# A change to a kernel

A Trainium2 kernel in raw Bass for eight cores. Each change is traced through the code before it is run; then its result is given, and at the end why.

## The inputs

From the reference program:

~~~python
D_MODEL = 1024
BATCH = 16
SEQ = 256
DEPTH = 2
DEC_BATCH = 4
DEC_SEQ = 1024
PAST_LEN = 512
GRID_W = 64
MIX_WIDTH = 1024
MLA_HEADS = 4
NOPE_DIM = 128
ROPE_DIM = 64
V_DIM = 128
QK_DIM = NOPE_DIM + ROPE_DIM
MLA_WIDTH = MLA_HEADS * V_DIM
Q_LORA = 384
KV_LORA = 256
POOL_GROUPS = 4
POOL_GROUP_DIM = 64
POOL_WIDTH = POOL_GROUPS * POOL_GROUP_DIM
POOL_WINDOWS = (2, 4, 8, 16)
CONV_WIDTH = 256
CONV_K = 3
IN_SPLITS = (Q_LORA, KV_LORA, ROPE_DIM, MLA_WIDTH, POOL_WIDTH, POOL_WIDTH,
             CONV_WIDTH, CONV_WIDTH, CONV_WIDTH, CONV_WIDTH)
IN_WIDTH = sum(IN_SPLITS)
ROPE_BASE = 10000.0
AXIS_DIM = ROPE_DIM // 2
Q_BLOCK = 128
ATTN_SCALE = QK_DIM ** -0.5
EPS = 1e-6
def setup_inputs(seed: int = 0) -> dict:
    key = jax.random.key(seed)
    ks = jax.random.split(key, 24)
    f32 = jnp.float32
    nrm = lambda k, s, sc: jax.random.normal(k, s, f32) * sc
    gain = lambda k, s: 1.0 + 0.1 * jax.random.normal(k, s, f32)
    return {
        "x_prompt": nrm(ks[0], (BATCH, SEQ, D_MODEL), 1.0),
        "x_sample": nrm(ks[1], (DEC_BATCH, DEC_SEQ, D_MODEL), 1.0),
        "cache_ckv": nrm(ks[2], (DEC_BATCH, DEPTH, PAST_LEN, KV_LORA), 1.0),
        "cache_krope": nrm(ks[3], (DEC_BATCH, DEPTH, PAST_LEN, ROPE_DIM), 1.0),
        "c": nrm(ks[4], (DEC_BATCH, D_MODEL), 1.0),
        "c_ctx": nrm(ks[5], (D_MODEL,), 1.0),
        "w_mod": nrm(ks[6], (DEPTH, D_MODEL, 3 * D_MODEL), 0.5 * D_MODEL ** -0.5),
        "b_mod": nrm(ks[7], (DEPTH, 3 * D_MODEL), 0.02),
        "g_norm": gain(ks[8], (DEPTH, D_MODEL)),
        "w_in": nrm(ks[9], (DEPTH, D_MODEL, IN_WIDTH), D_MODEL ** -0.5),
        "g_q": gain(ks[10], (DEPTH, Q_LORA)),
        "w_uq": nrm(ks[11], (DEPTH, Q_LORA, MLA_HEADS * QK_DIM), Q_LORA ** -0.5),
        "g_kv": gain(ks[12], (DEPTH, KV_LORA)),
        "w_ukv": nrm(ks[13], (DEPTH, KV_LORA, MLA_HEADS * (NOPE_DIM + V_DIM)), KV_LORA ** -0.5),
        "pool_w": nrm(ks[14], (DEPTH, POOL_GROUPS, POOL_GROUP_DIM, POOL_GROUP_DIM), POOL_GROUP_DIM ** -0.5),
        "pool_s": gain(ks[15], (DEPTH, POOL_WIDTH)),
        "conv_w": nrm(ks[16], (DEPTH, CONV_K, CONV_WIDTH), CONV_K ** -0.5),
        "w_out": nrm(ks[17], (DEPTH, MIX_WIDTH, D_MODEL), MIX_WIDTH ** -0.5),
        "g_final": gain(ks[18], (D_MODEL,)),
    }
~~~

## The kernel

This version passes the check below. Parts that the changes do not touch are left out, as marked.

~~~python
import contextlib
import numpy as np
import concourse.bass as bass
import concourse.mybir as mybir
from concourse.bass_utils import run_bass_kernel_spmd
F32 = mybir.dt.float32
BF = mybir.dt.bfloat16
AF = mybir.ActivationFunctionType
ALU = mybir.AluOpType
D = 1024
T = 1024
NKEY = 1536
DEPTH = 2
IN_W = 2816
ATTN_SCALE = 192 ** -0.5
EPS = 1e-6
BIG = 1.0e30
# ... lines 18 to 25 stand in the diff
]
CHUNK = {(kind, idx): (li, col - c0, w) for li, (c0, w, chunks) in enumerate(WIN_LOADS) for kind, idx, col in chunks}
BIAS = {chunk: i for i, chunk in enumerate(c for c in CHUNK if c[0] != "px")}
# ... lines 29 to 31 left out
GATE_ROW = {"gm": 0, "gp": 4, "gc": 6}
W_CONV, W_SQ, W_PX, W_CKV, W_KR, W_RS, W_ROPE, W_ALL = 0, 3088, 5648, 6672, 8720, 9744, 11792, 12816
# ... lines 34 to 43 left out
def all_pieces():
    return [p for l in range(DEPTH) for p in mod_pieces(l)]
OPENING = [("cq", 0, 0), ("cq", 0, 1), ("cq", 1, 0), ("cq", 1, 1), ("cq", 2, 0), ("cq", 2, 1), ("ckv", 0, 0)]
# ... lines 47 to 66 stand in the diff
        prep.append(("qn" if i % 2 == 0 else "qr", h, half))
        if i % 2 == 1:
            prep.append(("kn", i // 4, 1 + i // 2 % 2))
        if i % 4 == 3:
            prep.append(("pool", 0, i // 4))
    conv = []
    n = 0
    for li in (3, 4, 5):
        if l == 0:
            steps.append(("bias", (li,)))
        for kind, idx, _ in WIN_LOADS[li][2]:
            for half in range(2):
                if kind == "cc" and idx == 1 and half == 0:
                    steps += conv
                    conv = []
# ... lines 82 to 90 stand in the diff
    late = [("pooly", 0, 0), ("pooly", 0, 1)] + [("pool", 1, g) for g in range(4)] + [("pooly", 1, 0), ("pooly", 1, 1)]
    late = prep + late
    for kt in range(12):
        steps.append(("v", kt))
# ... lines 95 to 123 left out
        self.made, self.count, self.passed = {}, {}, {}
    def sig(self, sem, *names, by=1):
        self.count[sem] = self.count.get(sem, 0) + by
        for n in names:
            self.made[n] = (sem, self.count[sem])
        return self.sems[sem] if self.known else self.sems["any"]
    def at(self, eng, *names):
        if not self.known:
            return [(self.sems["any"], 1)]
        best = {}
        for n in names:
            if n is not None:
                sem, v = self.known[n]
                best[sem] = max(best.get(sem, 0), v)
        out = []
        for sem, v in best.items():
            if self.passed.get((eng, sem), 0) < v:
                self.passed[(eng, sem)] = v
                out.append((self.sems[sem], v))
        return out
class Banks:
    def __init__(self):
        self.of, self.held, self.turn = {}, {}, 0
    def take(self, tile, n=8, bank=None):
        if bank is None:
            bank = self.turn % n
            self.turn += 1
        before = self.held.get(bank)
        self.held[bank] = tile
        self.of[tile] = bank
        return bank, (None if before is None else ("free", before))
def build_once(known, names):
# ... lines 156 to 170 left out
    with contextlib.ExitStack() as stack:
        def sb(name, shape, dt):
            return stack.enter_context(nc.sbuf_tensor(name, list(shape), dt))
        xT = sb("xT_s", (128, 8, T), F32)
        hT = sb("hT", (128, 8, T), BF)
        mixT = sb("mixT", (128, 8, T), BF)
        ring = [sb("ring%d" % i, (128, 4096), BF) for i in range(3)]
        work = sb("work", (128, W_ALL), F32)
# ... lines 179 to 184 left out
        pwpad = [sb("pwpad%d" % i, (128, 4, 128), BF) for i in range(DEPTH)]
        cs = sb("cs_s", (128, T), F32)
# ... lines 187 to 189 left out
        ones = sb("ones", (128, 128), BF)
# ... lines 191 to 199 left out
        scb = sb("scb", (128, 8), BF)
# ... lines 201 to 203 left out
        bias = sb("bias", (128, len(BIAS)), F32)
        modT = sb("modT", (128, DEPTH, 24), F32)
        gs = sb("gs", (128, DEPTH, 8), F32)
# ... lines 207 to 216 left out
        pxtok = work[:, W_PX:W_PX + 1024].bitcast(BF)
        ckvT = work[:, W_CKV:W_CKV + 2048].rearrange("p (a b) -> p a b", a=2)
        krT = work[0:64, W_KR:W_KR + 1024]
        pooledT = work[64:128, W_KR:W_KR + 1024].bitcast(BF).rearrange("p (a b) -> p a b", a=4)
        rs = [work[:, W_RS + i * 1024:W_RS + (i + 1) * 1024] for i in range(2)]
# ... lines 222 to 225 left out
        probT = [work[:, W_CKV + i * 1536:W_CKV + (i + 1) * 1536].bitcast(BF).rearrange("p (k q) -> p k q", k=12)
                 for i in range(3)]
        recT = [work[:, W_ROPE + i * 256:W_ROPE + (i + 1) * 256] for i in range(2)]
        gateR = [work[:, W_ROPE + 512 + i * 256:W_ROPE + 512 + (i + 1) * 256] for i in range(2)]
# ... lines 230 to 235 stand in the diff
                 [ring[win_slot(l, 5)][:, i * 1024:(i + 1) * 1024] for i in range(4)] for l in range(DEPTH)]
        xnb = [work[:, W_CKV + i * 512:W_CKV + (i + 1) * 512] for i in range(4)]
        psS = [stack.enter_context(nc.psum_tensor("psS%d" % i, [128, 1536], F32)) for i in range(2)]
        psO = [stack.enter_context(nc.psum_tensor("psO%d" % i, [128, 512], F32)) for i in range(2)]
        psG = [psS[i][:, c * 512:(c + 1) * 512] for i in range(2) for c in range(3)] + [psO[0][:, :], psO[1][:, :]]
        sems = {n: stack.enter_context(nc.semaphore("s_" + n)) for n in names}
        m = Marks(known, sems)
        sig, at = m.sig, m.at
        banks = Banks()
        def hsl(half):
            return slice(half * 512, (half + 1) * 512)
        block = stack.enter_context(nc.Block())
        @block.tensor
        def _(e):
# ... lines 250 to 261 left out
                tiles = [("st", 0, half) for half in range(2)]
# ... lines 263 to 272 left out
            def first_scale(k):
                tile = ("scale", k)
                b, free = banks.take(tile, bank=7)
                for s, v in at("pe", free, ("wmod", 0, 8 + k), "scb"):
                    e.wait_ge(s, v)
                for kk in range(8):
                    ins = e.matmul(psG[b][:, 0:1], mscale[k][:, kk * 128:(kk + 1) * 128], scb[:, kk:kk + 1],
                                   start=(kk == 0), stop=(kk == 7))
# ... lines 281 to 299 stand in the diff
                for li in loads:
                    for s, v in at("pe", ("win", 0, li)):
                        e.wait_ge(s, v)
                    slot, w = ring[win_slot(0, li)], WIN_LOADS[li][1]
                    for kind, idx, _ in WIN_LOADS[li][2]:
# ... lines 305 to 310 left out
                                ins = e.matmul(psG[b][:, n:n + 1], slot[:, k * w + off:k * w + off + 128],
                                               shiftb[:, k:k + 1], start=(k == 0), stop=(k == 7))
# ... lines 313 to 321 stand in the diff
                        if k == 0:
                            _, free = banks.take((kind, 0, idx, half), bank=i)
# ... lines 324 to 328 left out
                            e.wait_ge(s, v)
                        ins = e.matmul(psG[i], slot[:, k * w + off:k * w + off + 128], hT[:, k, hsl(half)],
# ... lines 331 to 337 stand in the diff
                b, free = banks.take(("late",))
                for s, v in at("pe", free, "scb"):
# ... lines 340 to 347 left out
            def ramp_piece(l, i):
                if i == 0:
                    _, free = banks.take(("ramp", l), bank=7)
# ... lines 351 to 369 left out
            def win(l, kind, idx, half):
                li, off, w = CHUNK[kind, idx]
# ... lines 372 to 378 stand in the diff
                for k in range(8):
                    for s, v in at("pe", ("h", l, k, half)):
                        e.wait_ge(s, v)
                    ins = e.matmul(psG[b], slot[:, k * w + off:k * w + off + 128], hT[:, k, hsl(half)],
                                   start=(k == 0), stop=(k == 7))
                ins.then_inc(sig("pe_win", (kind, l, idx, half), ("win used", l, li)), 1)
            def win_together(l, half):
                slot, w = ring[win_slot(l, 0)], WIN_LOADS[0][1]
                frees = [banks.take(("cq", l, idx, half)) for idx in range(3)]
                for k in range(8):
                    for idx in range(3):
# ... lines 390 to 397 left out
                        if k == 7:
                            ins.then_inc(sig("pe_win", ("cq", l, idx, half), ("win used", l, 0)), 1)
            def px(l, jp):
# ... lines 401 to 456 left out
            def stage(l):
                for step in stage_steps(l):
# ... lines 459 to 477 left out
                        mod_piece(step[1:])
                    elif step[0] == "shift":
# ... lines 480 to 487 stand in the diff
                _, h, t = unit(u)
                for c in range(3):
                    b, free = banks.take(("S", l, u, c), bank=3 * (u % 2) + c)
                    for s, v in at("pe", free, ("kn out", l, h, c), ("qn out", l, h, t // 4)):
# ... lines 492 to 510 left out
            def values(l, p):
                _, h, _ = unit(2 * p)
# ... lines 513 to 555 left out
            def attention(l):
# ... lines 557 to 584 left out
                else:
                    for q in (2, 3):
                        for oc in range(8):
                            last_wout(q, oc)
                            if oc == 3:
# ... lines 590 to 597 stand in the diff
                attention(l)
        @block.scalar
        def _(e):
            def rstd(tile, half, nfeat, out, name, free=None):
                b = banks.of[tile]
                for s, v in at("act", tile, "eps", free):
                    e.wait_ge(s, v)
                e.activation(out=out[:, hsl(half)], in_=psG[b], func=AF.Ln, scale=1.0 / nfeat,
                             bias=epsT[:, 0:1]).then_inc(sig("a_rs", ("free", tile), ("ln", name, half)), 1)
                for s, v in at("act", ("ln", name, half)):
                    e.wait_ge(s, v)
                e.activation(out=out[:, hsl(half)], in_=out[:, hsl(half)], func=AF.Exp,
                             scale=-0.5).then_inc(sig("a_rs", ("rs", name, half)), 1)
# ... lines 611 to 621 left out
            def last_rstd(q):
                tile = ("st", DEPTH, "q", q)
# ... lines 624 to 626 left out
                e.activation(out=out, in_=psG[banks.of[tile]][:, 0:256], func=AF.Ln, scale=1.0 / D,
                             bias=epsT[:, 0:1]).then_inc(sig("a_rs", ("free", tile), ("ln", "last", q)), 1)
                for s, v in at("act", ("ln", "last", q)):
                    e.wait_ge(s, v)
                e.activation(out=out, in_=out, func=AF.Exp, scale=-0.5).then_inc(sig("a_rs", ("rs", "last", q)), 1)
            def modulate(l, c, half):
# ... lines 633 to 635 left out
                e.activation(out=hT[:, c, hsl(half)], in_=xnb[c % 4], func=AF.Identity, scale=gs[:, l, c:c + 1],
                             bias=modT[:, l, c:c + 1]).then_inc(sig("a_h", ("h", l, c, half)), 1)
            def latent_square(l, kind, idx, half):
                shift = bias[:, BIAS[kind, idx]:BIAS[kind, idx] + 1] if l == 0 else 0.0
                if kind == "cq":
# ... lines 641 to 643 left out
                    e.activation(out=sqs[:, idx, hsl(half)], in_=cqT[idx][:, hsl(half)], func=AF.Square,
                                 bias=shift).then_inc(sig("a_win", ("cqsq", l, idx, half)), 1)
                else:
                    for s, v in at("act", ("ckv out", l, idx, half) if l else ("ckv raw", idx, half),
                                   None if l else ("bias", kind, idx)):
# ... lines 649 to 660 stand in the diff
                        shift = bias[:, BIAS[kind, idx]:BIAS[kind, idx] + 1] if l == 0 else 0.0
                        if kind in ("cq", "ckv"):
# ... lines 663 to 673 stand in the diff
                                e.wait_ge(s, v)
# ... lines 675 to 683 stand in the diff
                        for s, v in at("act", name, ("S", l - 1, NU - 1) if l else None):
                            e.wait_ge(s, v)
                        e.activation(out=knT[h][:, kb * 512:(kb + 1) * 512], in_=psG[banks.of[name]],
                                     func=AF.Copy).then_inc(sig("a_kn", ("free", name), ("kn out", l, h, kb)), 1)
                    elif step[0] == "pool":
                        _, jh, g = step
# ... lines 690 to 692 left out
                        e.activation(out=pooledT[:, g, :], in_=psG[banks.of[name]][0:64, :], func=AF.Copy).then_inc(
# ... lines 694 to 749 left out
            e.activation(out=scb[:], in_=small["cvec"][:], func=AF.Silu).then_inc(sig("a_scb", "scb"), 1)
            for s, v in at("act", "eps"):
                e.wait_ge(s, v)
            e.activation(out=warm[:], in_=epsT[:], func=AF.Ln).then_inc(sig("a_scb"), 1)
            for c in range(8):
                square(0, c, 0)
# ... lines 756 to 761 stand in the diff
        @block.vector
        def _(e):
            roped = []
            def first_scale(k):
                name = ("scale", k)
                for s, v in at("dve", name, "b1"):
                    e.wait_ge(s, v)
                e.scalar_tensor_tensor(out=gs[:, 0, k:k + 1], in0=psG[7][:, 0:1], scalar=b1[:, k:k + 1],
                                       in1=small["g_normT"][:, 0, k:k + 1], op0=ALU.add, op1=ALU.mult).then_inc(
                    sig("d_mod", ("free", name), ("gs", 0, k)), 1)
            def first_shift():
# ... lines 773 to 775 left out
                e.tensor_tensor(out=shiftb[:, :], in0=psG[banks.of[name]][:, 0:8], in1=small["b_modT"][:, 0, 0:8],
                                op=ALU.add).then_inc(sig("d_mod", ("free", name), "shiftb"), 1)
            def col_bias(loads):
                name = ("bias", loads)
                ps = psG[banks.of[name]]
                made = [(kind, idx) for li in loads for kind, idx, _ in WIN_LOADS[li][2] if kind != "px"]
# ... lines 782 to 788 stand in the diff
                e.tensor_copy(out=bias[:, c0:c0 + len(made)], in_=ps[:, 0:len(made)]).then_inc(
                    sig("d_bias", ("free", name), *[("bias",) + chunk for chunk in made]), 1)
            def latent_shift():
                for kind, idx in (("cq", 0), ("cq", 1), ("cq", 2), ("ckv", 0), ("ckv", 1)):
                    out = cqT[idx] if kind == "cq" else ckvT[:, idx, :]
                    i = BIAS[kind, idx]
                    for s, v in at("dve", ("bias", kind, idx), (kind + " raw", idx, 1), (kind + "sq", 0, idx, 0),
                                   (kind + "sq", 0, idx, 1)):
# ... lines 797 to 802 stand in the diff
                e.tensor_tensor(out=modT[:, 1, 8:16], in0=psG[banks.of["late",]][:, 0:8], in1=small["b_modT"][:, 1, 8:16],
                                op=ALU.add).then_inc(sig("d_mod", ("free", ("late",)), ("modT", 1, 15)), 1)
                scales(1)
            def mod_piece(piece):
# ... lines 807 to 810 left out
                e.tensor_tensor(out=modT[:, l, j:j + 1], in0=psG[banks.of[name]][:, 0:1], in1=small["b_modT"][:, l, j:j + 1],
                                op=ALU.add).then_inc(sig("d_mod", ("free", name), ("modT", l, j)), 1)
            def scales(l):
                for s, v in at("dve", ("modT", l, 15)):
# ... lines 815 to 827 stand in the diff
                    else:
                        e.scalar_tensor_tensor(out=out1, in0=ps[rows, :], scalar=shift[rows, :], in1=cs[rows, hsl(half)],
                                               op0=ALU.add, op1=ALU.mult).then_inc(
                            sig("d_rope", made + (name,), *free), 1)
                for s, v in at("dve", made + ("b",)):
                    e.wait_ge(s, v)
                e.tensor_tensor(out=out, in0=ropeA, in1=ropeB, op=ALU.add).then_inc(sig("d_rope", made), 1)
            def rope_key(l, half):
                tile = ("kr", l, 0, half)
# ... lines 837 to 843 stand in the diff
                              in_=krT[:, hsl(half)]).then_inc(sig("d_win", ("kr bf", l, half)), 1)
            def win(l, kind, idx, half):
                tile = (kind, l, idx, half)
                if kind in GATE_ROW or kind == "cc":
# ... lines 848 to 850 left out
                ps = psG[banks.of[tile]]
                if kind == "cq":
                    for s, v in at("dve", ("exp", l - 1, NU - 1) if l else None):
                        e.wait_ge(s, v)
                    e.tensor_copy(out=cqT[idx][:, hsl(half)], in_=ps).then_inc(
                        sig("d_win", ("free", tile), ("cq out", l, idx, half) if l else ("cq raw", idx, half)), 1)
                elif kind == "ckv":
                    for s, v in at("dve", ("h", l, 7, 1) if l else None):
# ... lines 859 to 864 stand in the diff
                    for s, v in at("dve", ("cqn", l, 2), ("conv", l, 0) if idx else None, None if l else ("bias", kind, idx)):
                        e.wait_ge(s, v)
                    made = ("free", tile), ("cb out", l, idx, half)
                    if l == 0:
                        i = BIAS[kind, idx]
                        e.tensor_scalar(out=cbT[:, hsl(half)], in0=ps, scalar1=bias[:, i:i + 1], scalar2=None,
                                        op0=ALU.add).then_inc(sig("d_win", *made), 1)
                    else:
                        e.tensor_copy(out=cbT[:, hsl(half)], in_=ps).then_inc(sig("d_win", *made), 1)
                elif kind == "ch":
# ... lines 875 to 878 left out
                    made = ("free", tile), ("z", l, idx, half)
                    if l == 0:
                        i = BIAS[kind, idx]
                        e.scalar_tensor_tensor(out=z, in0=ps, scalar=bias[:, i:i + 1], in1=acc[:, hsl(half)],
                                               op0=ALU.add, op1=ALU.mult).then_inc(sig("d_win", *made), 1)
                    else:
                        e.tensor_tensor(out=z, in0=ps, in1=acc[:, hsl(half)], op=ALU.mult).then_inc(sig("d_win", *made), 1)
            def norms(l):
# ... lines 887 to 934 left out
            def small_tile(l, tile):
# ... lines 936 to 941 left out
                if kind == "pooly":
                    _, half, c = tile
# ... lines 944 to 948 left out
                elif kind == "qn":
                    _, h, half = tile
                    for s, v in at("dve", ("S", l - 1, NU - 1) if l else None):
                        e.wait_ge(s, v)
                    e.tensor_copy(out=qnT[h][:, hsl(half)], in_=ps).then_inc(
                        sig("d_small", ("free", name), ("qn out", l, h, half)), 1)
                else:
                    _, h, half = tile
# ... lines 957 to 959 left out
            def xn(l, c, half):
# ... lines 961 to 963 left out
                e.tensor_tensor(out=xnb[c % 4], in0=xT[:, c, hsl(half)], in1=rs[0][:, hsl(half)],
                                op=ALU.mult).then_inc(sig("d_xn", ("xn", l, c, half)), 1)
            def stage(l):
                for step in stage_steps(l):
                    if step[0] == "win":
# ... lines 969 to 982 stand in the diff
                    elif step[0] == "norms":
                        norms(l)
# ... lines 985 to 988 left out
                    elif step == ("shift", 7):
                        first_shift()
# ... lines 991 to 996 stand in the diff
            def scores_out(l, u):
                for s, v in at("dve", ("S", l, u), ("exp", l, u - 2) if u > 1 else ("conv", l, 1),
# ... lines 999 to 1008 left out
            def finish(l, p):
                half, h, t = unit(2 * p)
                cols = slice(t * 128, t * 128 + 256)
                made = [("mix", l, h, half)] if p % 2 else []
                for s, v in at("dve", ("Ofull", l, p), ("gateR", l, p)):
                    e.wait_ge(s, v)
                e.tensor_tensor(out=mixT[:, h, cols], in0=psG[6 + p % 2][:, 0:256], in1=gateR[p % 2],
                                op=ALU.mult).then_inc(sig("d_fin", ("free", ("O", l, p)), *made), 1)
# ... lines 1017 to 1091 left out
            e.memset(ones[:], 1.0).then_inc(sig("d_init", "ones"), 1)
            e.memset(epsT[:], EPS).then_inc(sig("d_init", "eps"), 1)
            for l in range(DEPTH):
                e.memset(pwpad[l][:], 0.0).then_inc(sig("d_init", "zero pw"), 1)
            for c in range(8):
                for s, v in at("dve", ("x", c)):
                    e.wait_ge(s, v)
                e.tensor_tensor(out=sqx[1][:, c, :], in0=xT[:, c, hsl(1)], in1=xT[:, c, hsl(1)],
                                op=ALU.mult).then_inc(sig("d_sq", ("sq", 0, c, 1)), 1)
            for s, v in at("dve", "const A"):
# ... lines 1102 to 1115 stand in the diff
                            op0=ALU.mult).then_inc(sig("d_init", "gqs"), 1)
            for l in range(DEPTH):
                for i in range(2):
                    for j, kk in enumerate((0, 2)):
                        e.tensor_scalar(out=nwb[:, l, i, j:j + 1], in0=small["conv_wT"][:, l, i, kk:kk + 1],
                                        scalar1=small["convfix"][:, 0:1], scalar2=-1.0, op0=ALU.mult,
                                        op1=ALU.mult).then_inc(sig("d_init", "nwb"), 1)
# ... lines 1123 to 1126 left out
        def _(e):
            pieces = all_pieces()
            def first_scale(k):
                e.dma_start(out=mscale[k], in_=dr["w_mod"][0, 8 + k]).then_inc(
                    sig("mscale%d" % k, ("wmod", 0, 8 + k), by=16), 16)
            def first_shift(k):
                e.dma_start(out=mshift[k], in_=dr["w_mod"][0, k]).then_inc(
# ... lines 1134 to 1154 left out
            def load_win(l, li, before):
                c0, w, _ = WIN_LOADS[li]
                slot = win_slot(l, li)
                for s, v in at("pool", before):
                    e.wait_ge(s, v)
                e.dma_start(out=ring[slot][:, 0:8 * w], in_=dr["w_in"][l][:, 8 * c0:8 * (c0 + w)]).then_inc(
                    sig("ring%d" % slot, ("win", l, li), by=16), 16)
# ... lines 1162 to 1175 left out
            def load_q(l):
                for s, v in at("pool", ("ramp", l - 1) if l else None):
                    e.wait_ge(s, v)
                e.dma_start(out=wq[:, :, :].rearrange("p k n -> p (k n)"), in_=dr["w_uq"][l]).then_inc(
                    sig("wq", ("wq", l), by=16), 16)
# ... lines 1181 to 1207 left out
            def gates(l, p):
# ... lines 1209 to 1212 left out
                e.tensor_tensor(out=gateR[p % 2], in0=recT[p % 2], in1=mixT[:, h, t * 128:t * 128 + 256],
                                op=ALU.mult).then_inc(sig("p_g", ("gateR", l, p)), 1)
            def conv_gates(l, i):
                for s, v in at("pool", ("conv", l, i, 4), ("cb out", l, i, 0), ("cb out", l, i, 1)):
                    e.wait_ge(s, v)
                e.tensor_tensor(out=acc, in0=acc, in1=cbT, op=ALU.mult).then_inc(sig("p_conv", ("conv", l, i, 5)), 1)
                for s, v in at("pool", ("conv", l, i, 5), ("gate", l, 6 + i, 0), ("gate", l, 6 + i, 1)):
                    e.wait_ge(s, v)
                e.tensor_tensor(out=mixT[:, 6 + i, :], in0=acc, in1=mixT[:, 6 + i, :], op=ALU.mult).then_inc(
                    sig("p_conv", ("conv", l, i), ("mix", l, 6 + i, 0), ("mix", l, 6 + i, 1)), 1)
            for s, v in at("pool", ("x", 4)):
# ... lines 1224 to 1244 stand in the diff
                    load_win(l, 2, ("wo", l - 1, 7, 1))
                    load_piece(9)
# ... lines 1247 to 1259 stand in the diff
                            load_kr(0)
                    elif step == ("v", 0):
                        load_ramp(l)
# ... lines 1263 to 1292 left out
        def _(e):
            for n in CONST_A:
                e.dma_start(out=small[n][:], in_=dr[n][:]).then_inc(sig("constA", "const A", by=16), 16)
            for c in range(8):
                e.dma_start(out=xT[:, c, :], in_=dr["xT"][c * 128:(c + 1) * 128, :]).then_inc(
# ... lines 1298 to 1304 stand in the diff
                for s, v in at("sp", ("kr out", l, 1), ("win", l, 5)):
                    e.wait_ge(s, v)
                e.dma_start(out=dr["krT_out"][l, :, :], in_=krT).then_inc(sig("kro", ("kro", l), by=16), 16)
# ... lines 1308 to 1312 left out
                for u in range(NU):
# ... lines 1314 to 1317 left out
                    e.dma_start_transpose(out=probT[p % 3][:, :, (u % 2) * 128:(u % 2) * 128 + 128],
                                          in_=prob[u % 5]).then_inc(sig("pt%d" % (u % 5), ("PT", l, u), by=16), 16)
            for q in (0, 2, 3):
                cols = hsl(0) if q == 0 else slice(q * 256, (q + 1) * 256)
                for c in range(8):
                    for s, v in at("sp", ("y", c, q)):
                        e.wait_ge(s, v)
                    e.dma_start(out=dr["yT"][c * 128:(c + 1) * 128, cols], in_=xT[:, c, cols]).then_inc(
# ... lines 1326 to 1329 left out
def build_program():
    _, m = build_once({}, ["any"])
    nc, _ = build_once(dict(m.made), sorted(m.count))
    return nc
POOL_WINDOWS = (2, 4, 8, 16)
def _pool_blocks(seq_len):
    L = seq_len
# ... lines 1337 to 1356 left out
def _rope_tables(L, identity):
# ... lines 1358 to 1360 left out
    else:
        rows = L // 64
        row = np.repeat(np.arange(rows), 64).astype(np.float64)
# ... lines 1364 to 1367 left out
    cs = np.zeros((128, L), np.float32)
    cs[0:32] = cos.T
    cs[32:64] = cos.T
    cs[64:96] = -sin.T
    cs[96:128] = sin.T
# ... lines 1373 to 1379 stand in the diff
    cols = [h * 192 + i for h in range(4) for i in range(128)]
    for h in range(4):
        r = h * 192 + 128
        cols += list(range(r, r + 64)) + list(range(r + 32, r + 64)) + list(range(r, r + 32))
# ... lines 1384 to 1415 left out
    for core in range(8):
# ... lines 1417 to 1459 left out
    for core in range(8):
# ... lines 1461 to 1470 left out
~~~

## The check

Each version is built for the chip and then run in the instruction-level simulator with its race detector on. The run must end, and the outputs must be finite and agree with the reference within bounds. A version can fail by a data race, a semaphore race, a deadlock, NaN or inf, wrong values, a read of memory that it has not written, or a refusal by the build. The simulator fills memory that was never written with NaN and refuses most reads of bytes that still belong to an earlier tile. The race detector takes semaphore waits and drains, with what follows from them, as order. Queue order serves between TensorE's matmuls and transposes, except in the row-tile case below; on another engine it does not order a compute instruction's write after an earlier compute instruction's read, whatever the distance. It also counts as data races, when nothing orders them, two engines on one PSUM bank and 32-partition quadrant, reads included; two matmuls from different row tiles of one tiling mode into one bank and quadrant; and two Pool instructions in which different Q7 cores both read or both write the same 16 partitions, the cores being counted from each operand's start partition. A wait on an engine's compute instruction covers its earlier compute instructions. Most reads of SBUF or PSUM bytes last written under another tensor's name are refused, padding included.

## Change 1, to the kernel above

~~~diff
--- before.py
+++ after.py
@@ -18,8 +18,8 @@
 NU = 32
 WIN_LOADS = [
     (0, 512, [("cq", 0, 0), ("cq", 1, 128), ("cq", 2, 256), ("ckv", 0, 384)]),
-    (512, 512, [("ckv", 1, 512), ("gm", 0, 640), ("gm", 1, 768), ("gm", 2, 896)]),
-    (1024, 512, [("kr", 0, 1024), ("gm", 3, 1152), ("px", 0, 1280)]),
+    (512, 512, [("ckv", 1, 512), ("kr", 0, 640), ("px", 0, 768)]),
+    (1024, 512, [("gm", 0, 1024), ("gm", 1, 1152), ("gm", 2, 1280), ("gm", 3, 1408)]),
     (1536, 512, [("gc", 0, 1536), ("gc", 1, 1664), ("cc", 0, 1792), ("ch", 0, 1920)]),
     (2048, 512, [("cb", 0, 2048), ("gp", 0, 2176), ("gp", 1, 2304), ("cc", 1, 2432)]),
     (2560, 256, [("ch", 1, 2560), ("cb", 1, 2688)]),
@@ -47,20 +47,21 @@
 def stage_steps(l):
     if l == 0:
         steps = [("win",) + tile for tile in OPENING]
-        steps += [("win", "ckv", 0, 1), ("win", "ckv", 1, 0), ("win", "ckv", 1, 1), ("shift", 0)]
-        for i in range(6):
-            steps += [("win", "gm", i // 2, i % 2), ("shift", i + 1)]
-        steps += [("shift", 7), ("bias", (0, 1)), ("bias", (2,))]
-        steps += [("win", "kr", 0, 0), ("win", "kr", 0, 1), ("win", "gm", 3, 0), ("win", "gm", 3, 1), ("latent",)]
-        steps += [("nq", 0), ("nq", 1), ("nkv", 0), ("nkv", 1), ("norms",)] + [("kn", h, 0) for h in range(3)]
+        steps += [("win", "ckv", 0, 1), ("win", "ckv", 1, 0), ("win", "ckv", 1, 1), ("win", "kr", 0, 0), ("win", "kr", 0, 1)]
+        steps += [("px", jp) for jp in range(4)] + [("win", "gm", i // 2, i % 2) for i in range(4)]
+        steps += [("shift", k) for k in range(8)] + [("bias", (0, 1)), ("bias", (2,)), ("latent",)]
+        steps += [("win", "gm", i // 2, i % 2) for i in range(4, 8)]
+        steps += [("nq", 0), ("nq", 1), ("nkv", 0), ("nkv", 1), ("norms",)] + [("kn", h, 0) for h in range(4)]
     else:
         steps = [("win", "cq", 0, 0), ("xst", 1), ("win", "cq", 1, 0), ("xn", 1)]
-        steps += [("win", kind, idx, 0) for kind, idx in (("cq", 2), ("ckv", 0), ("ckv", 1), ("gm", 0))]
-        steps += [("win", kind, idx, 1) for kind, idx in (("cq", 0), ("cq", 1), ("cq", 2), ("ckv", 0), ("ckv", 1), ("gm", 0))]
-        steps += [("win", "gm", 1, 0), ("win", "gm", 1, 1), ("nq", 0), ("nq", 1), ("nkv", 0), ("nkv", 1), ("norms",)]
-        for h, chunk in enumerate((("gm", 2), ("kr", 0), ("gm", 3))):
-            steps += [("win", *chunk, 0), ("win", *chunk, 1), ("kn", h, 0)]
-    steps += [("px", jp) for jp in range(4)] + [("kn", 3, 0)]
+        steps += [("win", kind, idx, 0) for kind, idx in (("cq", 2), ("ckv", 0), ("ckv", 1), ("kr", 0))]
+        steps += [("win", kind, idx, 1) for kind, idx in (("cq", 0), ("cq", 1), ("cq", 2), ("ckv", 0), ("ckv", 1), ("kr", 0))]
+        steps += [("nq", 0), ("nq", 1), ("nkv", 0), ("nkv", 1), ("px", 0), ("px", 1), ("norms",)]
+        steps += [("px", 2), ("kn", 0, 0), ("px", 3), ("kn", 1, 0)]
+        for i in range(8):
+            steps.append(("win", "gm", i // 2, i % 2))
+            if i in (1, 3):
+                steps.append(("kn", 2 + i // 2, 0))
     prep = []
     for i in range(16):
         h, half = i // 4, i // 2 % 2
@@ -82,9 +83,10 @@
                 steps.append(("win", kind, idx, half))
                 if kind == "cb" and half == 1:
                     conv += [("conv", idx, k) for k in range(7)]
-                for _ in range(1 + n % 2):
+                for _ in range((0 if n < 3 else 2) if l == 0 else 1 + n % 2):
                     if prep:
                         steps.append(prep.pop(0))
+                for _ in range(1 + n % 2):
                     if conv:
                         steps.append(conv.pop(0))
                 n += 1
@@ -230,6 +232,11 @@
         sqx = [work[:, W_SQ:W_SQ + 2048].bitcast(BF).rearrange("p (a b) -> p a b", a=8), mixT[:, :, 0:512]]
         mscale = [work[:, o + i * 512:o + (i + 1) * 512].bitcast(BF) for o, n in ((W_CONV, 6), (W_PX, 2)) for i in range(n)]
         mshift = [t[:, 0:1024] for t in (*knT, *qnT)]
+        xr32 = mixT[:, :, :].rearrange("p a b -> p (a b)").bitcast(F32)
+        xr = {k: xr32[:, (k - 2) * 1024:(k - 1) * 1024] for k in range(2, 6)}
+        xr.update({k: work[:, W_SQ + (k - 6) * 1024:W_SQ + (k - 5) * 1024] for k in (6, 7)})
+        pxraw = work[:, W_RS:W_RS + 2048]
+        krraw = work[:, W_KR:W_KR + 1024]
         pxb = qnT[3][:, :].bitcast(F32)
         mlate = [t[:, :] for t in mslot] + [work[:, i * 512:(i + 1) * 512].bitcast(BF) for i in range(5)]
         mramp = [[wq[:, i, 0:1024] for i in range(3)] +
@@ -281,19 +288,20 @@
                 ins.then_inc(sig("pe_mod", tile), 1)
             def first_shift(k):
                 if k == 0:
-                    _, free = banks.take(("shift",), bank=7)
+                    _, free = banks.take(("shift",))
                     for s, v in at("pe", free, "scb"):
                         e.wait_ge(s, v)
+                b = banks.of["shift",]
                 for s, v in at("pe", ("wmod", 0, k)):
                     e.wait_ge(s, v)
                 for kk in range(8):
-                    ins = e.matmul(psG[7][:, k:k + 1], mshift[k][:, kk * 128:(kk + 1) * 128], scb[:, kk:kk + 1],
+                    ins = e.matmul(psG[b][:, k:k + 1], mshift[k][:, kk * 128:(kk + 1) * 128], scb[:, kk:kk + 1],
                                    start=(kk == 0), stop=(kk == 7))
                 if k == 7:
                     ins.then_inc(sig("pe_mod", ("shift",)), 1)
             def col_bias(loads):
                 name = ("bias", loads)
-                b, free = banks.take(name, bank={(0, 1): 1, (2,): 7}.get(loads))
+                b, free = banks.take(name)
                 for s, v in at("pe", free, "shiftb"):
                     e.wait_ge(s, v)
                 n = 0
@@ -313,9 +321,16 @@
                         n += kind != "px"
                 ins.then_inc(sig("pe_bias", name, *[("win used", 0, li) for li in loads]), 1)
             def opening():
-                first_scale(0)
-                first_scale(1)
-                for k in range(8):
+                def busy(n):
+                    for _ in range(n):
+                        e.matmul(psG[6][:, 0:256], ones[:, :], ones[:, 0:1].broadcast_to([128, 256]), start=True, stop=True)
+                def busy_zeros(n):
+                    for s, v in at("pe", "zero pw"):
+                        e.wait_ge(s, v)
+                    for _ in range(n):
+                        e.matmul(psG[0][:, 0:256], pwpad[1][:, 0, :], ones[:, 0:1].broadcast_to([128, 256]),
+                                 start=False, stop=False)
+                def chunk(k):
                     for i, (kind, idx, half) in enumerate(OPENING):
                         li, off, w = CHUNK[kind, idx]
                         slot = ring[win_slot(0, li)]
@@ -331,7 +346,22 @@
                                        start=(k == 0), stop=(k == 7))
                         if k == 7:
                             ins.then_inc(sig("pe_win", (kind, 0, idx, half), ("win used", 0, li)), 1)
-                    if k + 2 < 8:
+                first_scale(0)
+                busy(6)
+                first_scale(1)
+                busy(4)
+                chunk(0)
+                first_scale(2)
+                chunk(1)
+                first_scale(3)
+                chunk(2)
+                chunk(3)
+                first_scale(4)
+                busy_zeros(6)
+                first_scale(5)
+                for k in range(4, 8):
+                    chunk(k)
+                    if k < 6:
                         first_scale(k + 2)
                 banks.turn = 0
             def late_pieces():
@@ -372,7 +402,7 @@
                 slot = ring[win_slot(l, li)]
                 bank = None
                 if l == 0:
-                    bank = {("ckv", 0, 1): 7, ("gm", 2, 1): 0, ("kr", 0, 0): 1}.get((kind, idx, half))
+                    bank = {("ckv", 0, 1): 7}.get((kind, idx, half))
                 b, free = banks.take((kind, l, idx, half), bank=bank)
                 for s, v in at("pe", free, ("win", l, li)):
                     e.wait_ge(s, v)
@@ -480,8 +510,6 @@
                         first_shift(step[1])
                     elif step[0] == "bias":
                         col_bias(step[1])
-                        if step[1] == (2,):
-                            banks.turn = 2
                     elif step[0] in ("v", "pool", "pooly", "kn", "qn", "qr"):
                         small_tile(l, step)
             def scores(l, u):
@@ -590,8 +618,8 @@
                                 last_stat(0) if q == 2 else last_stat(2)
                     last_stat(3)
             first_stats()
-            for i in range(8):
-                e.matmul(psG[6], ones[:, :], sqx[1][:, i, :], start=True, stop=True)
+            for i in range(12):
+                e.matmul(psG[6], ones[:, :], ones[:, 0:1].broadcast_to([128, 512]), start=True, stop=True)
             opening()
             for l in range(DEPTH):
                 stage(l)
@@ -649,12 +677,22 @@
                         e.wait_ge(s, v)
                     e.activation(out=sqs[:, 3 + idx, hsl(half)], in_=ckvT[:, idx, hsl(half)], func=AF.Square,
                                  bias=shift).then_inc(sig("a_win", ("ckvsq", l, idx, half)), 1)
+            def gate(l, kind, idx, half):
+                tile = (kind, l, idx, half)
+                shift = bias[:, BIAS[kind, idx]:BIAS[kind, idx] + 1] if l == 0 else 0.0
+                row = GATE_ROW[kind] + idx
+                for s, v in at("act", tile, ("st", l, 1), ("wo", l - 1, 7, 1) if l else ("bias", kind, idx)):
+                    e.wait_ge(s, v)
+                e.activation(out=mixT[:, row, hsl(half)], in_=psG[banks.of[tile]], func=AF.Silu,
+                             bias=shift).then_inc(sig("a_win", ("free", tile), ("gate", l, row, half)), 1)
             def stage(l):
                 for step in stage_steps(l):
-                    if step == ("bias", (0, 1)):
+                    if step == ("bias", (2,)):
                         for half in range(2):
                             for kind, idx in (("cq", 0), ("cq", 1), ("cq", 2), ("ckv", 0), ("ckv", 1)):
                                 latent_square(0, kind, idx, half)
+                            for i in range(4) if half == 0 else ():
+                                gate(0, "gm", i // 2, i % 2)
                     elif step[0] == "win":
                         _, kind, idx, half = step
                         tile = (kind, l, idx, half)
@@ -663,11 +701,8 @@
                             if l > 0:
                                 latent_square(l, kind, idx, half)
                         elif kind in GATE_ROW:
-                            row = GATE_ROW[kind] + idx
-                            for s, v in at("act", tile, ("st", l, 1), ("wo", l - 1, 7, 1) if l else ("bias", kind, idx)):
-                                e.wait_ge(s, v)
-                            e.activation(out=mixT[:, row, hsl(half)], in_=psG[banks.of[tile]], func=AF.Silu,
-                                         bias=shift).then_inc(sig("a_win", ("free", tile), ("gate", l, row, half)), 1)
+                            if l > 0 or kind != "gm" or idx > 1:
+                                gate(l, kind, idx, half)
                         elif kind == "cc":
                             for s, v in at("act", tile, ("cqn", l, 2), ("conv", l, 0) if idx else None,
                                            None if l else ("bias", kind, idx)):
@@ -675,9 +710,9 @@
                             e.activation(out=acc[:, hsl(half)], in_=psG[banks.of[tile]], func=AF.Identity,
                                          bias=shift).then_inc(sig("a_win", ("free", tile), ("cc out", l, idx, half)), 1)
                     elif step[0] == "nq":
-                        rstd(("nq", l, step[1]), step[1], 384, rs[1], ("q", l), ("Ofull", l - 1, 14) if l else None)
+                        rstd(("nq", l, step[1]), step[1], 384, rs[1], ("q", l), ("Ofull", l - 1, 14) if l else ("px out", 0, 3))
                     elif step[0] == "nkv":
-                        rstd(("nkv", l, step[1]), step[1], 256, rs[0], ("kv", l), ("xn", l, 7, 1) if l else ("h", 0, 7, 1))
+                        rstd(("nkv", l, step[1]), step[1], 256, rs[0], ("kv", l), ("xn", l, 7, 1) if l else ("px out", 0, 3))
                     elif step[0] == "kn":
                         _, h, kb = step
                         name = ("kn", l, h, kb)
@@ -756,6 +791,11 @@
             for half in range(2):
                 rstd(("st", 0, half), half, D, rs[0], ("x", 0))
             e.activation(out=warm[:], in_=epsT[:], func=AF.Silu).then_inc(sig("a_warm", "warm"), 1)
+            for k in range(2, 8):
+                for s, v in at("act", ("xr", k), ("gs", 0, k)):
+                    e.wait_ge(s, v)
+                e.activation(out=hT[:, k, hsl(0)], in_=xr[k][:, 0:512], func=AF.Identity,
+                             scale=gs[:, 0, k:k + 1]).then_inc(sig("a_h", ("h", 0, k, 0)), 1)
             for l in range(DEPTH):
                 stage(l)
                 attention(l)
@@ -782,7 +822,7 @@
                 c0 = BIAS[made[0]]
                 for s, v in at("dve", name):
                     e.wait_ge(s, v)
-                if loads == (2,):
+                if loads == (0, 1):
                     for i in range(2):
                         e.tensor_copy(out=pxb[:, i * 256:(i + 1) * 256], in_=ps[:, 256:512]).then_inc(
                             sig("d_bias", ("bias", "px")), 1)
@@ -797,6 +837,13 @@
                         e.wait_ge(s, v)
                     e.tensor_scalar(out=out, in0=out, scalar1=bias[:, i:i + 1], scalar2=None, op0=ALU.add).then_inc(
                         sig("d_win", (kind + " out", 0, idx, 0), (kind + " out", 0, idx, 1)), 1)
+            def px_shift():
+                for jp in range(4):
+                    cols = slice(jp * 512, (jp + 1) * 512)
+                    for s, v in at("dve", ("px raw", jp), ("bias", "px")):
+                        e.wait_ge(s, v)
+                    e.tensor_tensor(out=pxtok[:, cols], in0=pxraw[:, cols], in1=pxb, op=ALU.add).then_inc(
+                        sig("d_win", ("px out", 0, jp)), 1)
             def late_pieces():
                 for s, v in at("dve", ("late",)):
                     e.wait_ge(s, v)
@@ -815,13 +862,14 @@
                     e.wait_ge(s, v)
                 e.scalar_tensor_tensor(out=gs[:, l, :], in0=modT[:, l, 8:16], scalar=1.0, in1=small["g_normT"][:, l, :],
                                        op0=ALU.add, op1=ALU.mult).then_inc(sig("d_mod", ("gs", l)), 1)
-            def rope(tile, half, out, made, shift=None):
-                ps = psG[banks.of[tile]]
-                for s, v in at("dve", tile, "cs", roped[-1] if roped else None, ("bias", "kr", 0) if shift is not None else None):
+            def rope(tile, half, out, made, raw=None, shift=None):
+                ps = psG[banks.of[tile]] if raw is None else raw
+                for s, v in at("dve", tile if raw is None else ("kr raw", half), "cs", roped[-1] if roped else None,
+                               None if raw is None else ("bias", "kr", 0)):
                     e.wait_ge(s, v)
                 roped.append(made)
                 for out1, rows, name in ((ropeA, slice(0, 64), "a"), (ropeB, slice(64, 128), "b")):
-                    free = [("free", tile)] if name == "b" else []
+                    free = [("free", tile)] if name == "b" and raw is None else []
                     if shift is None:
                         e.tensor_tensor(out=out1, in0=ps[rows, :], in1=cs[rows, hsl(half)],
                                         op=ALU.mult).then_inc(sig("d_rope", made + (name,), *free), 1)
@@ -837,7 +885,8 @@
                 for s, v in at("dve", tile, ("Ofull", l - 1, 15) if l else None, ("mix", l - 1, 3, 1) if l else None):
                     e.wait_ge(s, v)
                 i = BIAS["kr", 0]
-                rope(tile, half, krT[:, hsl(half)], ("kr out", l, half), None if l else bias[:, i:i + 1])
+                rope(tile, half, krT[:, hsl(half)], ("kr out", l, half), None if l else krraw[:, hsl(half)],
+                     None if l else bias[:, i:i + 1])
                 for s, v in at("dve", ("kr out", l, half), ("S", l - 1, NU - 1) if l else None):
                     e.wait_ge(s, v)
                 e.tensor_copy(out=krall[0:64, 512 + half * 512:1024 + half * 512],
@@ -859,6 +908,9 @@
                         e.wait_ge(s, v)
                     e.tensor_copy(out=ckvT[:, idx, hsl(half)], in_=ps).then_inc(
                         sig("d_win", ("free", tile), ("ckv out", l, idx, half) if l else ("ckv raw", idx, half)), 1)
+                elif kind == "kr" and l == 0:
+                    e.tensor_copy(out=krraw[:, hsl(half)], in_=ps).then_inc(
+                        sig("d_win", ("free", tile), ("kr raw", half)), 1)
                 elif kind == "kr":
                     rope_key(l, half)
                 elif kind == "cb":
@@ -969,14 +1021,11 @@
                         win(l, *step[1:])
                     elif step[0] == "px":
                         jp = step[1]
-                        for s, v in at("dve", ("px", l, jp), ("PT", l - 1, NU - 1) if l else ("bias", "px")):
+                        for s, v in at("dve", ("px", l, jp), ("PT", l - 1, NU - 1) if l else None):
                             e.wait_ge(s, v)
-                        out, ps = pxtok[:, jp * 512:(jp + 1) * 512], psG[banks.of[("px", l, jp)]]
-                        made = ("free", ("px", l, jp)), ("px out", l, jp)
-                        if l == 0:
-                            e.tensor_tensor(out=out, in0=ps, in1=pxb, op=ALU.add).then_inc(sig("d_win", *made), 1)
-                        else:
-                            e.tensor_copy(out=out, in_=ps).then_inc(sig("d_win", *made), 1)
+                        cols, ps = slice(jp * 512, (jp + 1) * 512), psG[banks.of[("px", l, jp)]]
+                        e.tensor_copy(out=pxraw[:, cols] if l == 0 else pxtok[:, cols], in_=ps).then_inc(
+                            sig("d_win", ("free", ("px", l, jp)), ("px raw", jp) if l == 0 else ("px out", l, jp)), 1)
                     elif step[0] == "xn":
                         for c in range(8):
                             xn(l, c, 1)
@@ -991,6 +1040,9 @@
                     elif step[0] == "bias":
                         col_bias(step[1])
                     elif step[0] == "latent":
+                        px_shift()
+                        rope_key(0, 0)
+                        rope_key(0, 1)
                         latent_shift()
                     elif step[0] in ("v", "pool", "pooly", "kn", "qn", "qr"):
                         small_tile(l, step)
@@ -1102,14 +1154,27 @@
                 e.wait_ge(s, v)
             e.tensor_scalar(out=b1[:, :], in0=small["b_modT"][:, 0, 8:16], scalar1=1.0, scalar2=None,
                             op0=ALU.add).then_inc(sig("d_init", "b1"), 1)
+            def normed(k):
+                for s, v in at("dve", ("x", k), ("rs", ("x", 0), 0), ("rs", ("x", 0), 1), ("st", 0, 0), ("st", 0, 1)):
+                    e.wait_ge(s, v)
+                e.tensor_tensor(out=xr[k], in0=xT[:, k, :], in1=rs[0], op=ALU.mult).then_inc(sig("d_xn", ("xr", k)), 1)
+            normed(2)
             for k in range(8):
                 first_scale(k)
-                for half in range(2):
-                    for s, v in at("dve", ("x", k), ("rs", ("x", 0), half), ("gs", 0, k)):
-                        e.wait_ge(s, v)
-                    e.scalar_tensor_tensor(out=hT[:, k, hsl(half)], in0=xT[:, k, hsl(half)], scalar=gs[:, 0, k:k + 1],
-                                           in1=rs[0][:, hsl(half)], op0=ALU.mult, op1=ALU.mult).then_inc(
-                        sig("d_h", ("h", 0, k, half)), 1)
+                for s, v in at("dve", ("gs", 0, k)):
+                    e.wait_ge(s, v)
+                if k < 2:
+                    for half in range(2):
+                        e.scalar_tensor_tensor(out=hT[:, k, hsl(half)], in0=xT[:, k, hsl(half)], scalar=gs[:, 0, k:k + 1],
+                                               in1=rs[0][:, hsl(half)], op0=ALU.mult, op1=ALU.mult).then_inc(
+                            sig("d_h", ("h", 0, k, half)), 1)
+                else:
+                    for s, v in at("dve", ("xr", k)):
+                        e.wait_ge(s, v)
+                    e.tensor_scalar(out=hT[:, k, hsl(1)], in0=xr[k][:, 512:1024], scalar1=gs[:, 0, k:k + 1], scalar2=None,
+                                    op0=ALU.mult).then_inc(sig("d_h", ("h", 0, k, 1)), 1)
+                for kk in {2: (3,), 3: (4, 5), 4: (6,), 5: (7,)}.get(k, ()):
+                    normed(kk)
             for s, v in at("dve", "const B"):
                 e.wait_ge(s, v)
             e.tensor_scalar(out=gqs[:], in0=small["g_qT"][:], scalar1=-ATTN_SCALE, scalar2=None,
@@ -1224,21 +1289,20 @@
                 e.wait_ge(s, v)
             slot = ring[win_slot(0, 0)]
             e.dma_start(out=slot[:, 0:2048], in_=dr["w_in"][0][:, 0:2048]).then_inc(sig("win a", ("win a", 0, 0), by=16), 16)
-            for k in range(2):
+            for k in range(4):
                 first_scale(k)
             e.dma_start(out=slot[:, 2048:4096], in_=dr["w_in"][0][:, 2048:4096]).then_inc(
                 sig("ring%d" % win_slot(0, 0), ("win", 0, 0), by=16), 16)
-            for k in range(2, 8):
+            for k in range(4, 8):
                 first_scale(k)
             made = 0
             for l in range(DEPTH):
                 if l == 0:
                     load_win(0, 1, None)
+                    load_win(0, 2, None)
                     for k in range(8):
                         first_shift(k)
-                    load_win(0, 2, None)
                     load_kv(0)
-                    load_q(0)
                     made = 2
                 else:
                     load_win(l, 1, ("wo", l - 1, 3, 1))
@@ -1247,13 +1311,15 @@
                 for step in stage_steps(l):
                     if step == ("win", "ckv", 0, 1):
                         load_win(l, 3, ("win used", l, 0))
-                    elif step == ("win", "gm", 1, 1):
+                        if l == 0:
+                            load_q(0)
+                    elif step == ("norms",):
                         load_win(l, 4, ("win used", l, 1))
                         if l == 0:
                             load_pool()
                             for i in range(3):
                                 load_piece(i)
-                    elif step == ("px", 3):
+                    elif step == ("win", "gm", 3, 1) and l > 0 or step == ("kn", 0, 0) and l == 0:
                         load_win(l, 5, ("win used", l, 2))
                         if l == 0:
                             pool_consts()
@@ -1298,7 +1364,7 @@
                     sig("x%d" % c, ("x", c), by=16), 16)
             for n in CONST_B:
                 e.dma_start(out=small[n][:], in_=dr[n][:]).then_inc(sig("constB", "const B", by=16), 16)
-            for s, v in at("sp", ("wmod", 0, 7)):
+            for s, v in at("sp", ("win", 0, 2)):
                 e.wait_ge(s, v)
             e.dma_start(out=cs[:, :], in_=dr["cs"][:, :]).then_inc(sig("cs", "cs", by=16), 16)
             for l in range(DEPTH):
@@ -1373,7 +1439,7 @@
     return cs
 def _win_columns():
     cut = lambda a, n: list(range(a, a + n))
-    cols = cut(0, 640) + cut(704, 384) + cut(640, 64) + cut(672, 32) + cut(640, 32) + cut(1088, 384) + cut(2496, 256)
+    cols = cut(0, 640) + cut(640, 64) + cut(672, 32) + cut(640, 32) + cut(1216, 256) + cut(704, 512) + cut(2496, 256)
     cols += cut(1984, 128) + cut(2240, 128) + cut(1728, 128) + cut(1472, 256)
     return cols + cut(2112, 128) + cut(2368, 128) + cut(1856, 128)
 def _uq_columns():
~~~

### Trace

1. Hunks in the diff's order.
- `WIN_LOADS` and `_win_columns`: load 1 becomes ckv1, kr, px; load 2 becomes gm0-3.
- `stage_steps`: new order for both layers and a new prep cadence at l = 0.
- Buffers: `xr` over `mixT` and W_SQ, `pxraw` over W_RS, `krraw` over W_KR.
- PE: `first_shift` and `col_bias` take rotating banks; `busy`, `busy_zeros` and a regrouped `opening`; win bank overrides cut; `banks.turn = 2` removed; filler matmuls read `ones`.
- ACT: `gate` split out, gm0 and gm1 gates deferred, new rstd frees, ACT writes hT half 0 for k = 2..7.
- DVE: px bias taken from loads (0, 1), `px_shift`, rope from raw, kr raw copy, `normed`.
- Pool: order of DMAs and load points. SP: the cs load waits on `("win", 0, 2)`.

2. Columns. The splits give q 0-384, ckv 384-640, kr 640-704, gm 704-1216, px 1216-1472. New host order: 640 columns, then kr as 64+32+32 = 128, px `cut(1216, 256)`, gm `cut(704, 512)`: 640+128+256+512 = 1536, where gc begins. Starts 640, 768, 1024 match `WIN_LOADS`. px keeps offset 256 within its load (1280-1024 before, 768-512 now). The body of `px` is left out, so whether it takes its load from `CHUNK` cannot be seen.

3. Bias indices. CHUNK order gives cq 0-2, ckv 3-4, kr 5, gm 6-9. `col_bias((0, 1))` has six non-px chunks from c0 = 0; `(2,)` has four from c0 = 6. Both ranges are contiguous. px sits at `ps[:, 256:512]` of the (0, 1) tile, and the changed condition `loads == (0, 1)` reads that tile.

4. Does `opening` deadlock on bank 7? PE order: scale 0, scale 1 (needs free scale 0), chunk 0, scale 2, chunk 1, scale 3, chunks 2 and 3, scale 4, scale 5, chunk 4, scale 6, chunk 5, scale 7, chunks 6 and 7. DVE takes scale k in iteration k and needs only scale k plus `xr[k]`. `normed(2)` precedes the loop; 3 follows k = 2, 4 and 5 follow k = 3, 6 follows k = 4, 7 follows k = 5, so every `xr[k]` exists before its iteration. Chunk 3 needs scale 3, issued before chunk 2. No wait points backwards.

5. Filler matmuls. `busy` and the 12 starters write psG[6], which has no reader until chunk 0 starts bank 6 with `start=(k == 0)`; both are TensorE, in order. `busy_zeros` adds `pwpad[1]` zeros times ones to bank 0 with `start=False`, after chunk 3 has set the has-written bits of all 512 columns; by the Trainium skill's PSUM page an unflagged matmul adds there, so the sum is unchanged. `"zero pw"` holds the later memset's count, so `pwpad[1]` is written. A later load of pwpad sits behind `load_win(l, 4, ("win used", l, 1))`, and that mark's last l = 0 signal printed is the bias matmul after the opening. The WAR is ordered.

6. Does `xr` overwrite live squares? `xr[2..5]` cover 4 x 1024 fp32, all of mixT; `xr[6]` and `xr[7]` cover W_SQ 3088-5136, clear of mscale, whose first six slots end at 3072 and whose last two start at W_PX, 5648. `normed` waits on `("st", 0, 0)` and `("st", 0, 1)`, the PE readers of both sqx halves. The old filler that read `sqx[1]` after the stats is gone, so no later reader remains.

7. When is `xr` overwritten? ACT gates write mixT after waiting on a gm tile; PE reached that tile after chunk 7, which waited on `("h", 0, k, half)` from ACT (half 0) and DVE (half 1). Both readers are covered, ACT's own included, without leaning on ACT queue order. The deferred gates add a bias wait. `sqs` writes follow the bias, hence the same point.

8. `pxraw` covers rs[0] and rs[1]: 2048 fp32, four slices of 512. The first write waits on `("px", 0, jp)`, issued after the PE waited on `("h", 0, 7, 1)`, which stands after every `normed` read of rs[0] on DVE. The readers are in `px_shift`; the rstd writes to rs[1] and rs[0] now wait on `("px out", 0, 3)`. That mark covers the earlier slices as well. `pxtok` overlays mscale 6 and 7, whose PE reads came before.

9. `pxb` is `qnT[3]`, also mshift[7]. It is written after the bias tile, which needs shiftb and therefore the shift matmuls. It is read in `px_shift`; the qn write for head 3 comes after a PE matmul on the norm results, which DVE makes after `px_shift`. Ordered, with pxb last written under its own tensor.

10. `krraw` spans 128 partitions over krT and pooledT. `rope` reads `ps[rows, :]`, `shift[rows, :]` and `cs[rows, ...]`, all from partition 0 or all from 64, so the Trainium skill's warning about two SBUF inputs in different quadrants is not met. krT is written after the wait on `made + ("b",)`, past both reads of that half; the other half has other columns. pooledT's first write needs a PE pool tile issued after kn and qn tiles, which wait on norm outputs from DVE later than both `rope_key` calls. Closed.

11. Stage 0 banks: ckv(0,1) takes 7; ckv1 0, 1; kr 2, 3; px 4-7; gm 0-3; shift 4; bias (0,1) 5; bias (2,) 6; gm2/gm3 7, 0, 1, 2; nq 3, 4; nkv 5, 6. gm(2,1) needs bank 0 back from the gm(0,0) gate. ACT runs that at step `("bias", (2,))` after half-0 squares, which need raw copies and biases that PE and DVE have already reached. `latent_shift` waits for half-1 squares, after four gates that need no later DVE work. No cycle.

12. Pool order. Shift DMAs are issued before the wait on `("win used", 0, 0)`, which comes from bias (0, 1), so the shift can complete. Loads 4 and 5 move to `norms` and `("kn", 0, 0)`; prep kn steps have kb 1 or 2, so the latter occurs once. The wait for load 5 is on gm(3,1), the last use of load 2. At l = 1 load 4 waits on the uses of load 1; PE needs nothing from load 4 before px 3.

13. Cadence: prep holds 16+8+4 = 28 steps; 17 trips of 2 make 34 at l = 0, and any rest passes to `late`. Four kn with kb 0 appear in both layers.

14. Layer 1: kr now ropes earlier, but still waits on `("Ofull", l - 1, 15)` and `("mix", l - 1, 3, 1)`. px keeps its wait on PT 31, and DVE has passed the last `finish`. Who waits for the layer 0 krT store before krT is rewritten is in left-out lines; it is not decided here. cs now waits for load 2, a Pool DMA with `before` None; the next load of that slot follows PE's use, so the count is not mixed.

15. Weighing: no printed line yields a fault. The riskiest new access is `xr` over mixT and the squares, closed by `("st", 0, 0), ("st", 0, 1)` in `normed` and by the h waits before the gates. Open remains the unseen body of `px` and the krT store's wait. The forecast is a pass.

Verdict before the run: it passes the check (chance of passing: 77 in 100).

### Result

The version passed the check. It also gave the right result on a Trainium2 chip.

## Why change 1 passed

A near version failed with a data race:

~~~text
PsumBankConflict: PSUM bank conflict (core 0): DVE READ(psO1) and the earlier PE WRITE(psO1) both use PSUM bank 7, partitions 0-31, and nothing orders them: the earlier instruction is PE instruction #42 and engine DVE is only synchronized with PE instructions through #36.
Prior Instruction I-106 :  PE Matmult out=[dt.float32@psO1_set+256:[[512, 128], [1, 256]]] in=[dt.bfloat16@ones_set:[[128, 128], [0, 256]], dt.bfloat16@ones_set:[[128, 128], [1, 128]]] start_tensor_calc=True stop_tensor_calc=True tile_size=(128, 128) tile_position=(0, 0) 
[cut]
~~~

From that version to this one:

~~~diff
--- before.py
+++ after.py
@@ -324,5 +324,11 @@
                 def busy(n):
                     for _ in range(n):
-                        e.matmul(psG[7][:, 256:512], ones[:, :], ones[:, 0:1].broadcast_to([128, 256]), start=True, stop=True)
+                        e.matmul(psG[6][:, 0:256], ones[:, :], ones[:, 0:1].broadcast_to([128, 256]), start=True, stop=True)
+                def busy_zeros(n):
+                    for s, v in at("pe", "zero pw"):
+                        e.wait_ge(s, v)
+                    for _ in range(n):
+                        e.matmul(psG[0][:, 0:256], pwpad[1][:, 0, :], ones[:, 0:1].broadcast_to([128, 256]),
+                                 start=False, stop=False)
                 def chunk(k):
                     for i, (kind, idx, half) in enumerate(OPENING):
@@ -352,5 +358,5 @@
                 chunk(3)
                 first_scale(4)
-                busy(6)
+                busy_zeros(6)
                 first_scale(5)
                 for k in range(4, 8):
~~~

The place most easily broken is PSUM bank 7 during the opening. The scale tiles sit there, since `first_scale` takes `bank=7`, and DVE reads them as `psG[7][:, 0:1]` after waiting, of PE's work, only for the scale matmul. psG[7] is `psO[1]`.

The near version's fillers wrote `psG[7][:, 256:512]`. Its message names a PE Matmult of `ones` into psO1 at element 256, PE instruction #42, against a DVE read of psO1, with DVE synchronized only through #36. #42 is the sixth instruction after #36, which fits the last of `busy(6)` after `first_scale(0)`. That this read is the one in `first_scale` is likely, as the printed part of the message does not name its instruction. Disjoint columns do not help: the message counts bank and partitions, and the skill's PSUM page says the same of bank and quadrant.

In this version `busy` writes `psG[6][:, 0:256]`, before `chunk(0)` restarts bank 6 with `start=(k == 0)`. The later filler runs while groups are open in banks 0 to 6, where a matmul with `start=True` would destroy a partial sum, so `busy_zeros` writes bank 0 with `start=False` and zero weights. No other engine reads bank 0 between `chunk(0)` and the end of the opening tile there. By the PSUM page an unflagged matmul adds where the bits are set, and zero is added to `chunk(0)` to `chunk(3)`.

The trace in hindsight. The forecast was right. Step 5 decided it: it found the fillers in banks 6 and 0 and showed the added zeros to be harmless. It did not name the hazard the near version met, a filler in the scale tiles' bank 7 beside DVE's read, and step 15 ranked `xr` as the riskiest access instead.

Step 10 is right that the other half has other columns: the halves of krT and krraw lie in columns 0 to 511 and 512 to 1023. Step 12 gives the new place of load 5 for layer 0 only; at layer 1 the load is issued at `("win", "gm", 3, 1)`, which changes no conclusion. 

Steps 2 and 14 left doubts on unprinted lines: the body of `px` and the wait for the layer 0 krT store. The passing run met no fault at either of them.

To carry over. When filler matmuls are added beside accumulation tiles, check each filler's PSUM bank for another engine's read whose wait stops before the filler, whatever the columns, and whether a start flag would clear a group open in that bank.
